# A change to a kernel

A Trainium2 kernel in raw Bass for eight cores. Each change is traced through the code before it is run; then its result is given, and at the end why.

## The inputs

From the reference program:

~~~python
D_MODEL = 1024
BATCH = 8
SEQ = 4096
DEPTH = 1
DEC_BATCH = 2
DEC_SEQ = 8192
GRID_W = 64
MIX_WIDTH = D_MODEL
ATTN_WIDTH = MIX_WIDTH // 2
FOURIER_WIDTH = MIX_WIDTH - ATTN_WIDTH
HEAD_DIM = 64
N_Q_HEADS = ATTN_WIDTH // HEAD_DIM
N_KV_HEADS = 2
GQA_GROUP = N_Q_HEADS // N_KV_HEADS
KV_WIDTH = N_KV_HEADS * HEAD_DIM
N_FOURIER_GROUPS = 4
FOURIER_GROUP_DIM = FOURIER_WIDTH // N_FOURIER_GROUPS
ROPE_THETA = 10000.0
Q_BLOCK = 128
EPS = 1e-6
SPLITS = [ATTN_WIDTH,
          ATTN_WIDTH + KV_WIDTH,
          ATTN_WIDTH + 2 * KV_WIDTH,
          2 * ATTN_WIDTH + 2 * KV_WIDTH,
          2 * ATTN_WIDTH + 2 * KV_WIDTH + FOURIER_WIDTH]
IN_WIDTH = 2 * ATTN_WIDTH + 2 * KV_WIDTH + 2 * FOURIER_WIDTH
def setup_inputs(seed: int = 0) -> dict:
    key = jax.random.key(seed)
    ks = jax.random.split(key, 10)
    f32 = jnp.float32
    x_prompt = jax.random.normal(ks[0], (BATCH, SEQ, D_MODEL), f32)
    x_sample = jax.random.normal(ks[1], (DEC_BATCH, DEC_SEQ, D_MODEL), f32)
    ln_w = 1.0 + 0.02 * jax.random.normal(ks[2], (DEPTH, D_MODEL), f32)
    w_in = jax.random.normal(ks[3], (DEPTH, D_MODEL, IN_WIDTH), f32) * D_MODEL ** -0.5
    q_norm = 1.0 + 0.02 * jax.random.normal(ks[4], (DEPTH, HEAD_DIM), f32)
    k_norm = 1.0 + 0.02 * jax.random.normal(ks[5], (DEPTH, HEAD_DIM), f32)
    w_fourier = jax.random.normal(ks[6], (DEPTH, N_FOURIER_GROUPS, FOURIER_GROUP_DIM, FOURIER_GROUP_DIM), f32) * FOURIER_GROUP_DIM ** -0.5
    b_fourier = 0.02 * jax.random.normal(ks[7], (DEPTH, N_FOURIER_GROUPS, FOURIER_GROUP_DIM), f32)
    w_out = jax.random.normal(ks[8], (DEPTH, MIX_WIDTH, D_MODEL), f32) * MIX_WIDTH ** -0.5
    final_norm = 1.0 + 0.02 * jax.random.normal(ks[9], (D_MODEL,), f32)
    return {"x_prompt": x_prompt, "x_sample": x_sample, "ln_w": ln_w, "w_in": w_in,
            "q_norm": q_norm, "k_norm": k_norm, "w_fourier": w_fourier, "b_fourier": b_fourier,
            "w_out": w_out, "final_norm": final_norm}
~~~

## The kernel

This version passes the check below. Parts that the changes do not touch are left out, as marked.

~~~python
import contextlib
import numpy as np
import ml_dtypes
import concourse.bass as bass
import concourse.mybir as mybir
from concourse.bass_utils import run_bass_kernel_spmd
F32 = mybir.dt.float32
BF16 = mybir.dt.bfloat16
AF = mybir.ActivationFunctionType
ALU = mybir.AluOpType
AX = mybir.AxisListType
bf = ml_dtypes.bfloat16
D = 1024
INW = 2304
EPS = 1e-6
N_CORES = 8
def rope_tab(tok):
    tok = np.asarray(tok)
    row = (tok // 64).astype(np.float32)
    col = (tok % 64).astype(np.float32)
    inv = (np.float32(10000.0) ** (-np.arange(0, 32, 2, dtype=np.float32) / np.float32(32))).astype(np.float32)
    ang = np.concatenate([row[..., None] * inv, col[..., None] * inv], axis=-1).astype(np.float32)
    return np.concatenate([np.cos(ang), np.sin(ang)], axis=-1).astype(np.float32)
def pair(J, c):
    return (0, J // 2) if c == 0 else (c, J - c)
def chunk_cols(J, c):
    a, b = pair(J, c)
    n = 128 // J
    if c:
        return [(a + m * J, ri) for m in range(n) for ri in (0, 1)]
    cols = [(0, 0), (64, 0)]
    for k in [m * J for m in range(1, n)] + [b + m * J for m in range(n)]:
        if k < 64:
            cols += [(k, 0), (k, 1)]
    return cols
def stage1_cols(J, chunks):
    p = np.arange(128)
    out = []
    for c in chunks:
        for k1, ri in chunk_cols(J, c):
            a = 2 * np.pi * p * k1 / 128.0
            out.append(-np.sin(a) if ri else np.cos(a))
    return np.stack(out, 1) / np.sqrt(128.0)
def stage2_mat(J, c, tiles):
    S = 128 * J
    j = np.asarray(tiles, np.int64)
    cols = chunk_cols(J, c)
    out = np.zeros((len(cols), J, 2, 2, 128))
    for t, jt in enumerate(pair(J, c)):
        for p in range(128):
            k = J * p + jt
            th = 2 * np.pi * ((j * k) % S) / S
            for ci, (k1, ri) in enumerate(cols):
                if k1 == k % 128:
                    s = 1.0
                elif (128 - k1) % 128 == k % 128:
                    s = -1.0
                else:
                    continue
                if ri == 0:
                    out[ci, :, 0, t, p] = np.cos(th)
                    out[ci, :, 1, t, p] = -np.sin(th)
                else:
                    out[ci, :, 0, t, p] = s * np.sin(th)
                    out[ci, :, 1, t, p] = s * np.cos(th)
    out = out.reshape(2, 128, 512) / np.sqrt(J)
    return out.transpose(1, 0, 2)
def cs_mats():
    c = np.arange(128)
    a = 2 * np.pi * np.outer(c, c) / 128.0
    return (np.cos(a) / np.sqrt(128.0)).astype(np.float32), (np.sin(a) / np.sqrt(128.0)).astype(np.float32)
NP, NS, NT, NOWN = 32, 64, 96, 48
NC_P, NCH = 16, 24
def is_p(T):
    return T < NP
def nkt(C):
    return NP if C < NC_P else NS
SIZES = (2, 2)
S_BASE = (0, SIZES[0])
ACC = sum(SIZES)
BG = list(range(ACC + 1, 8))
UNITS = [(C, hp, kt) for C in range(NCH) for hp in range(4) for kt in range(nkt(C))]
GROUPS = []
_k = 0
while _k < len(UNITS):
    _n = SIZES[len(GROUPS) % 2]
    GROUPS.append(UNITS[_k:_k + _n])
    _k += _n
NG = len(GROUPS)
GROUP_OF = {u: i for i, g in enumerate(GROUPS) for u in g}
COST = {"tr": 450, "kv": 870, "u": 865, "y1": 216, "kt": 110, "q": 865, "qt": 220, "ga": 865, "gf": 870,
        "fx": 432, "fo": 436, "yt": 220, "out": 865}
def pass1(lo, hi):
    first = [("st", lo), ("st", lo + 1), ("h", lo), ("st", lo + 2), ("h", lo + 1), ("tr", lo)]
    its = []
    for T in range(lo, hi):
        it = []
        if T % 2 == 0:
            it.append(("rk", T // 2))
        if T + 3 < hi:
            it.append(("st", T + 3))
        if T + 2 < hi:
            it.append(("h", T + 2))
        if T + 1 < hi:
            it.append(("tr", T + 1))
        it += [("kv", T), ("u", T, 0), ("u", T, 1)]
        K = T // 2
        if T % 2 and T - lo >= 3:
            it.append(("kt", K - 1))
        if T > lo:
            it.append(("y1", T - 1))
        if T % 2:
            it.append(("kq", K))
        elif T > lo:
            it.append(("kn", K - 1))
        its.append(it)
    K = (hi - 1) // 2
    last = [("y1", hi - 1), ("kn", K), ("kt", K)]
    return first, its, last
def pre_chunk(C):
    A = 2 * C
    return [("q", A, 0), ("q", A, 1), ("q", A + 1, 0), ("q", A + 1, 1)]
def window(C):
    B, N = 2 * (C - 1), 2 * (C + 1)
    prev, nxt = C > 0, C + 1 < NCH
    out = []
    def add(cond, *es):
        if cond:
            out.extend(es)
    add(C == 0, ("wc", 16), ("wc", 17), ("wc", 18), ("wc", 19), ("ga", 0, 0), ("ga", 0, 1), ("ga", 1, 0), ("ga", 1, 1))
    add(nxt, ("rq", N), ("rq", N + 1))
    add(True, ("yl", C))
    add(prev, ("yt", B))
    add(True, ("gf", C, 0, 0), ("gf", C, 0, 1))
    add(prev, ("yt", B + 1))
    add(True, ("gf", C, 1, 0), ("gf", C, 1, 1))
    add(nxt, ("hl", C + 1))
    add(True, ("fx", C, 0))
    add(prev, ("out", B, 0, 0), ("out", B, 0, 1))
    add(True, ("fx", C, 1))
    add(prev, ("out", B, 1, 0), ("out", B, 1, 1))
    add(True, ("fo", C, 0))
    add(prev, ("os", B))
    add(nxt, ("q", N, 0), ("q", N, 1))
    add(True, ("fx", C, 2))
    add(prev, ("of", B), ("out", B + 1, 0, 0), ("out", B + 1, 0, 1))
    add(nxt, ("qn", N))
    add(True, ("fx", C, 3))
    add(prev, ("out", B + 1, 1, 0), ("out", B + 1, 1, 1))
    add(True, ("fo", C, 1))
    add(prev, ("os", B + 1))
    add(nxt, ("q", N + 1, 0), ("q", N + 1, 1), ("ga", N, 0), ("ga", N, 1), ("qt", N))
    add(prev, ("of", B + 1))
    add(nxt, ("qn", N + 1), ("ga", N + 1, 0), ("ga", N + 1, 1), ("qt", N + 1))
    if C == 0:
        k = 20
        late = []
        for i, x in enumerate(out):
            late.append(x)
            if i > 12 and k < 28 and x[0] not in ("u", "q", "ga", "gf", "out"):
                late.append(("wc", k))
                k += 1
        out = late
        assert k == 28
    return out
def tail(C):
    B = 2 * C
    return [("yt", B), ("yt", B + 1), ("out", B, 0, 0), ("out", B, 0, 1), ("out", B, 1, 0), ("out", B, 1, 1), ("os", B),
            ("out", B + 1, 0, 0), ("out", B + 1, 0, 1), ("of", B), ("out", B + 1, 1, 0), ("out", B + 1, 1, 1), ("os", B + 1), ("of", B + 1)]
def cost(x):
    return COST.get(x[0], 0)
def merge(main, side):
    def frac(xs):
        tot = float(sum(cost(x) for x in xs)) or 1.0
        c, out = 0.0, []
        for x in xs:
            second = x[0] in ("u", "q", "ga", "gf", "out") and x[-1] == 1
            out.append((out[-1][0] if second else c / tot, x))
            c += cost(x)
        return out
    both = [(f, 0, n, x) for n, (f, x) in enumerate(frac(main))] + [(f, 1, n, x) for n, (f, x) in enumerate(frac(side))]
    both.sort()
    return [x for _, _, _, x in both]
def make_plan():
    plan = []
    first, its, last = pass1(0, NP)
    plan += first[:3] + [("wc", k) for k in range(8)] + first[3:]
    for T, it in enumerate(its):
        plan += it
        if 16 <= T < 24:
            plan.append(("wc", 8 + T - 16))
        if T == 2:
            plan.append(("hl", 0))
        if T == 20:
            plan += [("rq", 0), ("rq", 1)]
        if T == 26:
            plan += [("q", 0, 0), ("q", 0, 1)]
        if T == 27:
            plan += [("q", 1, 0), ("q", 1, 1), ("qn", 0)]
        if T == 28:
            plan += [("qn", 1)]
        if T == 30:
            plan += [("qt", 0), ("qt", 1)]
    plan += last
    side_first, side_its, side_last = pass1(NP, NT)
    side = side_first + [x for it in side_its for x in it] + side_last
    total = float(sum(cost(x) for x in side))
    sides = [[] for _ in range(NC_P)]
    c, w = 0.0, 0
    for x in side:
        if not (x[0] == "u" and x[2] == 1):
            w = min(NC_P - 1, int(c / total * (NC_P - 0.2)))
        sides[w].append(x)
        c += cost(x)
    bg = []
    for C in range(NCH):
        m = merge(window(C), sides[C]) if C < NC_P else window(C)
        lo, hi = GROUP_OF[C, 0, 0], GROUP_OF[C, 3, nkt(C) - 1]
        tot = float(sum(cost(x) for x in m))
        c, span = 0.0, hi - lo - 6
        at = {}
        for x in m:
            at.setdefault(lo + 3 + int(c / tot * span), []).append(x)
            c += cost(x)
        bg.append(at)
    for i in range(NG):
        plan.append(("A", i))
        for at in bg:
            plan += at.get(i, [])
    plan += tail(NCH - 1)
    return plan
def place_loads(plan, slots):
    first, last = {}, {}
    for n, x in enumerate(plan):
        if x[0] == "st":
            first["x", x[1]] = n
        elif x[0] == "h":
            last["x", x[1]] = n
        elif x[0] == "wc":
            first["w", x[1]] = last["w", x[1]] = n
        elif x[0] == "out" and x[2] == 0 and x[3] == 0:
            first["r", x[1]] = n
        elif x[0] == "of":
            last["r", x[1]] = n
    free = [(-1, s) for s in range(slots)]
    holder = [None] * slots
    at, slot, before = {}, {}, {}
# ... lines 248 to 255 left out
    out = [("xl", k) for k in at.get(-1, [])]
    for n, x in enumerate(plan):
        out.append(x)
        out += [("xl", k) for k in at.get(n, [])]
    return out, slot, before
NX = 4
PLAN, XSLOT, XBEFORE = place_loads(make_plan(), NX)
XVAL, STORED = {}, {}
# ... lines 264 to 273 left out
BANK, BEFORE, LAST_USE = {}, {}, {}
_n, _banks = 0, list(range(8))
for _x in PLAN:
    if _x[0] == "A" and len(_banks) == 8:
        PRE_USE = dict(LAST_USE)
# ... lines 279 to 291 left out
GATE = {}
# ... lines 293 to 297 left out
GATE_SEQ = {n: k for k, n in GATE.items()}
SEQ_OF_C = {}
# ... lines 300 to 316 left out
        return "gs", GATE[use] + 1
    if k == "fx":
        return "xT", 4 * use[1] + use[2] + 1
    if k == "fo":
        return "fo", 2 * (2 * use[1] + use[2]) + 2
    if k == "yt":
        return "yTa", use[1] + 1
    return "ra", 2 * use[1] + use[2] + 1
def build():
    nc = bass.Bass("TRN2", target_bir_lowering=False)
    def din(name, shape, dt=F32):
        return nc.dram_tensor(name, list(shape), dt, kind="ExternalInput").ap()
    xp_d, xs_d = din("xp", [NP, 128, D]), din("xs", [NS, 128, D])
    ln_w = din("ln_w", [D])
    w_in = din("w_in", [D, INW])
    q_norm = din("q_norm", [64])
    k_norm = din("k_norm", [64])
    w_f = din("w_f", [4, 128, 128])
    b_f = din("b_f", [4, 128])
    w_out = din("w_out", [D, D])
    fnorm = din("fnorm", [D])
    rk_d = din("rk", [NT // 2, 128, 2, 64])
    fm_d = din("fm", [128, 160], BF16)
    mt_d = din("mt", [NCH, 128, 2, 512], BF16)
    cc_d = din("cc", [128, 128])
    sc_d = din("sc", [128, 128])
    yp_d = nc.dram_tensor("yp", [NP, 128, D], F32, kind="ExternalOutput").ap()
    yo_d = nc.dram_tensor("yo", [16, 128, D], F32, kind="ExternalOutput").ap()
    hts = nc.dram_tensor("hts", [NOWN, 128, D], BF16, kind="Internal").ap()
    ysp = nc.dram_tensor("ysp", [128, NP, 512], BF16, kind="Internal").ap()
    yss = nc.dram_tensor("yss", [32, NS, 512], BF16, kind="Internal").ap()
    st = contextlib.ExitStack()
    ARENA_BYTES = 207 * 1024
    arena = st.enter_context(nc.sbuf_tensor("arena", [128, ARENA_BYTES // 4], F32))
    psum = st.enter_context(nc.psum_tensor("psum", [128, 4096], F32))
    off = [0]
    def get(shape, dt):
        n = int(np.prod(shape))
        size = (n * (4 if dt == F32 else 2) + 31) // 32 * 32
        a = arena[:, off[0] // 4:(off[0] + size) // 4]
        off[0] += size
        assert off[0] <= ARENA_BYTES, off[0]
        if dt != F32:
            a = a.bitcast(dt)
        a = a[:, 0:n]
        if len(shape) == 2:
            a = a.rearrange("p (a b) -> p a b", b=shape[1])
        elif len(shape) == 3:
            a = a.rearrange("p (a b c) -> p a b c", b=shape[1], c=shape[2])
        return a
    names = ("consts_in ident_ones ident nh vones qc_mm qc wc st sq1 ms rs h trm hT kvm kx vx um ue ym ye "
             "ksq kss kms krs kn kr ktm kT qzero qm qx qsq qss qms qrs qn qr qtm qT gam th gs gfm fxm xT fom fo "
             "qk ex pv rc y ytm yTa om ra bn osq oss oms ors yo").split()
    S = {n: st.enter_context(nc.semaphore(n)) for n in names}
    for n, k in (("x_in", NX), ("stored", NX), ("hs", 3), ("hl", 1), ("rk_in", 2), ("rq_in", 2), ("yw", 2), ("yl", 2)):
        for i in range(k):
            S[n, i] = st.enter_context(nc.semaphore("%s%d" % (n, i)))
    ident = get((128,), BF16)
    fm = get((160,), BF16)
    lnw_col = get((8,), F32)
    gq = get((64,), F32)
    gk = get((64,), F32)
    bfc = get((4,), F32)
    fn_bc = get((D,), F32)
    qc = get((4, 2, 128), BF16)
    nhalf = get((8,), F32)
    wkv = get((8, 256), BF16)
    wu = get((8, 512), BF16)
    wqa = get((8, 1024), BF16)
    wgf = get((8, 512), BF16)
    wo = get((8, 1024), BF16)
    kT = {0: get((NP * 128,), BF16), 1: get((NS * 128,), BF16)}
    vx = {0: get((NP, 2, 65), BF16), 1: get((NS, 2, 65), BF16)}
    xb = [get((D,), F32) for _ in range(NX)]
    hb = [get((D,), BF16) for _ in range(2)]
    hT = [get((8, 128), BF16) for _ in range(3)]
    stt_ = [get((16,), F32) for _ in range(4)]
    kxf = [get((256,), F32) for _ in range(2)]
    ksq = get((256,), F32)
    kta, ktb = get((128,), F32), get((128,), F32)
    kb = [get((256,), BF16) for _ in range(2)]
    kst = [get((12,), F32) for _ in range(2)]
    rkt = [get((2, 64), F32) for _ in range(2)]
    ub = [get((512,), BF16) for _ in range(2)]
    yb = [get((512,), BF16) for _ in range(2)]
    hTc = get((2, 8, 128), BF16)
    qxf = [get((512,), F32) for _ in range(2)]
    qsq = get((512,), F32)
    qta, qtb = get((256,), F32), get((256,), F32)
    qb = [get((512,), BF16) for _ in range(2)]
    qst = [get((24,), F32) for _ in range(2)]
    rqt = [get((64,), F32) for _ in range(2)]
    qT = [get((4, 512), BF16) for _ in range(2)]
    sga = [get((2, 512), BF16) for _ in range(2)]
    sgf = get((4, 256), BF16)
    th = get((512,), F32)
    pT = [get((512 * max(SIZES),), BF16) for _ in range(3)]
    yb2 = get((2, 512), BF16)
    yTa = get((4, 256), BF16)
    yTf = [get((4, 256), BF16) for _ in range(2)]
    mtb = [get((2, 512), BF16) for _ in range(2)]
    y1b = [get((2, 512), BF16) for _ in range(2)]
    xT = [get((512,), BF16) for _ in range(4)]
    rcp = get((4,), F32)
    ost = [get((16,), F32) for _ in range(2)]
    cc_t, sc_t = qsq[:, 0:128], qsq[:, 128:256]
    wf_t = qxf[0].rearrange("p (g d) -> p g d", g=4)
    def bank(i, n=1):
        return psum[:, 512 * i:512 * (i + n)]
    def acc(t, ab):
        return bank(ACC)[:, (t * 2 + ab) * 65:(t * 2 + ab + 1) * 65]
    def job(T):
        return 0 if T < NP else 1
    def x_tile(T):
        return xp_d[T] if T < NP else xs_d[T - NP]
    CONSTS = 16 * 11
    def pe(e):
        def free(use):
            b = BEFORE[use]
            if b is not None:
                e.wait_ge(S[freed(b)[0]], freed(b)[1])
            return bank(BANK[use])
        def scores(i):
            g = GROUPS[i]
            if i < 2:
                for b in range(S_BASE[i], S_BASE[i] + SIZES[i]):
                    if PRE_USE.get(b) is not None:
                        e.wait_ge(S[freed(PRE_USE[b])[0]], freed(PRE_USE[b])[1])
            else:
                e.wait_ge(S["ex"], i - 1)
            for n, (C, hp, kt) in enumerate(g):
                jb = 0 if C < NC_P else 1
                if hp == 0 and kt == 0:
                    e.wait_ge(S["qT"], 2 * C + 2)
                    e.wait_ge(S["kT"], (NP if jb == 0 else NT) // 2)
                ins = e.matmul(bank(S_BASE[i % 2] + n), kT[jb][:, kt * 128:(kt + 1) * 128], qT[C % 2][:, hp, :], start=True, stop=True)
            ins.then_inc(S["qk"], 1)
        def values(i):
            g = GROUPS[i]
            e.wait_ge(S["ex"], i + 1)
            for n, (C, hp, kt) in enumerate(g):
                jb = 0 if C < NC_P else 1
                if kt == 0:
                    H = 4 * C + hp
                    if H:
                        e.wait_ge(S["y"], H)
                    if hp == 0:
                        e.wait_ge(S["vx"], NP if jb == 0 else NT)
                    if H == 0 and PRE_USE.get(ACC) is not None:
                        e.wait_ge(S[freed(PRE_USE[ACC])[0]], freed(PRE_USE[ACC])[1])
                for t in range(2):
                    for ab in range(2):
                        o = n * 512 + ab * 256 + t * 128
                        ins = e.matmul(acc(t, ab), pT[i % 3][:, o:o + 128], vx[jb][:, kt, ab, :],
                                       start=(kt == 0 and t == 0 and ab == 0), stop=(kt == nkt(C) - 1), skip_group_check=True)
            ins.then_inc(S["pv"], 1)
        e.wait_ge(S["consts_in"], CONSTS)
        for g in range(4):
            for ri, cst in enumerate((cc_t, sc_t)):
                e.matmul(bank(g * 2 + ri)[:, 0:128], cst, wf_t[:, g, :], start=True, stop=True).then_inc(S["qc_mm"], 1)
        e.wait_ge(S["qc"], 8)
        e.wait_ge(S["ident"], 1)
        scored = 0
        for x in PLAN:
            k = x[0]
            if k == "A":
                i = x[1]
                while scored <= min(i + 2, NG - 1):
                    scores(scored)
                    scored += 1
                values(i)
            elif k == "tr":
                T = x[1]
                e.wait_ge(S["h"], T + 1)
                ps = free(x).bitcast(BF16)
                for kc in range(8):
                    ins = e.transpose(ps[:, kc * 128:(kc + 1) * 128], hb[T % 2][:, kc * 128:(kc + 1) * 128], ident)
                ins.then_inc(S["trm"], 1)
            elif k == "kv":
                T = x[1]
                e.wait_ge(S["hT"], T + 1)
                e.wait_ge(S["wc"], 8)
                ps = free(x)
                for kc in range(8):
                    ins = e.matmul(ps[:, 0:256], hT[T % 3][:, kc, :], wkv[:, kc, :], start=(kc == 0), stop=(kc == 7))
                ins.then_inc(S["kvm"], 1)
            elif k == "u":
                T, part = x[1:]
                ps = free(x[:2]) if part == 0 else bank(BANK[x[:2]])
                for kc in range(4 * part, 4 * part + 4):
                    ins = e.matmul(ps, hT[T % 3][:, kc, :], wu[:, kc, :], start=(kc == 0), stop=(kc == 7))
                if part == 1:
                    ins.then_inc(S["um"], 1)
            elif k == "y1":
                T = x[1]
                e.wait_ge(S["ue"], T + 1)
                ps = free(x)
                if T < NP:
                    e.matmul(ps, fm[:, 0:128], ub[T % 2], start=True, stop=True).then_inc(S["ym"], 1)
                else:
                    e.matmul(ps[0:32, :], fm[:, 128:160], ub[T % 2], start=True, stop=True).then_inc(S["ym"], 1)
            elif k == "kt":
                K = x[1]
                e.wait_ge(S["kr"], 6 * (K + 1))
                ps = free(x).bitcast(BF16)
                for tl in range(2):
                    ins = e.transpose(ps[:, tl * 128:(tl + 1) * 128], kb[K % 2][:, tl * 128:(tl + 1) * 128], ident)
                ins.then_inc(S["ktm"], 1)
            elif k == "q":
                A, part = x[1:]
                C, t = A // 2, A % 2
                ps = free(x[:2]) if part == 0 else bank(BANK[x[:2]])
                if part == 0:
                    e.wait_ge(S["hl", 0], 16 * (C + 1))
                    e.wait_ge(S["wc"], 16)
                for kc in range(4 * part, 4 * part + 4):
                    ins = e.matmul(ps, hTc[:, t, kc, :], wqa[:, kc, 0:512], start=(kc == 0), stop=(kc == 7))
                if part == 1:
                    ins.then_inc(S["qm"], 1)
            elif k == "qt":
                A = x[1]
                e.wait_ge(S["qr"], 6 * (A + 1))
                ps = free(x).bitcast(BF16)
                for hp in range(4):
                    ins = e.transpose(ps[:, hp * 128:(hp + 1) * 128], qb[A % 2][:, hp * 128:(hp + 1) * 128], ident)
                ins.then_inc(S["qtm"], 1)
            elif k == "ga":
                A, part = x[1:]
                ps = free(x[:2]) if part == 0 else bank(BANK[x[:2]])
                if part == 0:
                    e.wait_ge(S["hl", 0], 16 * (A // 2 + 1))
                for kc in range(4 * part, 4 * part + 4):
                    ins = e.matmul(ps, hTc[:, A % 2, kc, :], wqa[:, kc, 512:1024], start=(kc == 0), stop=(kc == 7))
                if part == 1:
                    ins.then_inc(S["gam"], 1)
            elif k == "gf":
                C, f, part = x[1:]
                ps = free(x[:3]) if part == 0 else bank(BANK[x[:3]])
                if part == 0:
                    e.wait_ge(S["hl", 0], 16 * (C + 1))
                    e.wait_ge(S["wc"], 20)
                fc = 2 * f + part
                for kc in range(8):
                    ins = e.matmul(ps[:, part * 256:(part + 1) * 256], wgf[:, kc, fc * 128:(fc + 1) * 128], hTc[:, :, kc, :],
                                   start=(kc == 0), stop=(kc == 7))
                if part == 1:
                    ins.then_inc(S["gfm"], 1)
            elif k == "fx":
                C, g = x[1:]
                if g == 0:
                    e.wait_ge(S["yl", C % 2], 32 * (C // 2 + 1))
                ps = free(x)
                for b in range(2):
                    ins = e.matmul(ps, y1b[C % 2][:, b, g * 128:(g + 1) * 128], mtb[C % 2][:, b, :], start=(b == 0), stop=(b == 1))
                ins.then_inc(S["fxm"], 1)
            elif k == "fo":
                C, f = x[1:]
                e.wait_ge(S["xT"], 4 * C + 2 * f + 2)
                ps = free(x)
                for gg in range(2):
                    g = 2 * f + gg
                    for ri in range(2):
                        ins = e.matmul(ps[:, gg * 256:(gg + 1) * 256], qc[:, g, ri, :], xT[g][:, ri * 256:(ri + 1) * 256],
                                       start=(ri == 0), stop=(ri == 1))
                ins.then_inc(S["fom"], 1)
            elif k == "yt":
                B = x[1]
                e.wait_ge(S["y"], 4 * (B // 2 + 1))
                ps = free(x).bitcast(BF16)
                for c4 in range(4):
                    ins = e.transpose(ps[:, c4 * 128:(c4 + 1) * 128], yb2[:, B % 2, c4 * 128:(c4 + 1) * 128], ident)
                ins.then_inc(S["ytm"], 1)
            elif k == "out":
                B, half, part = x[1:]
                C, t = B // 2, B % 2
                ps = free(x[:3]) if part == 0 else bank(BANK[x[:3]])
                if part == 0:
                    e.wait_ge(S["yTa"], B + 1)
                    e.wait_ge(S["wc"], 28)
                    src = yTa
                else:
                    e.wait_ge(S["fo"], 4 * C + 4)
                    src = yTf[C % 2]
                for c4 in range(4):
                    ins = e.matmul(ps, src[:, c4, t * 128:(t + 1) * 128], wo[:, 4 * part + c4, half * 512:(half + 1) * 512],
                                   start=(part == 0 and c4 == 0), stop=(part == 1 and c4 == 3))
                if part == 1:
                    ins.then_inc(S["om"], 1)
    def act(e):
        for x in PLAN:
            k = x[0]
            if k == "A":
                i = x[1]
                g = GROUPS[i]
                e.wait_ge(S["qk"], i + 1)
                if i >= 3:
                    e.wait_ge(S["pv"], i - 2)
                elif i == 0:
                    e.wait_ge(S["st"], NP)
                e.activation(pT[i % 3][:, 0:512 * len(g)], bank(S_BASE[i % 2], len(g)), AF.Exp, scale=0.125).then_inc(S["ex"], 1)
            elif k == "st" and x[1] < NP:
                T = x[1]
                e.wait_ge(S["x_in", XSLOT["x", T]], XVAL["x", T])
                if T >= 1:
                    e.wait_ge(S["st"], T)
                if T >= 4:
                    e.wait_ge(S["rs"], T - 3)
                e.activation(pT[0][:, 0:1024], xb[XSLOT["x", T]], AF.Square, accum_out=stt_[T % 4][:, 0:1]).then_inc(S["st"], 1)
            elif k == "kv" and x[1] < NP:
                T = x[1]
                K = T // 2
                ps = bank(BANK[x])
                e.wait_ge(S["kvm"], T + 1)
                if K >= 2:
                    e.wait_ge(S["kr"], 6 * (K - 1))
                e.activation(kxf[K % 2][:, (T % 2) * 128:(T % 2 + 1) * 128], ps[:, 0:128], AF.Copy).then_inc(S["kx"], 1)
                e.activation(vx[0][:, T, :, 0:64], ps[:, 128:256].rearrange("p (a d) -> p a d", a=2), AF.Copy).then_inc(S["vx"], 1)
            elif k == "u" and x[2] == 1 and x[1] < NP:
                T = x[1]
                e.wait_ge(S["um"], T + 1)
                if T >= 2:
                    e.wait_ge(S["ym"], T - 1)
                e.activation(ub[T % 2], bank(BANK[x[:2]]), AF.Copy).then_inc(S["ue"], 1)
            elif k == "y1" and x[1] < NP:
                T = x[1]
                e.wait_ge(S["ym"], T + 1)
                if T >= 2:
                    e.wait_ge(S["yw", T % 2], 16 * (T // 2))
                e.activation(yb[T % 2], bank(BANK[x]), AF.Copy).then_inc(S["ye"], 1)
            elif k == "ga" and x[2] == 1:
                A = x[1]
                n = GATE[x[:2]]
                e.wait_ge(S["gam"], A + 1)
                if n >= 1:
                    e.wait_ge(S["gs"], n)
                e.activation(th, bank(BANK[x[:2]]), AF.Tanh, scale=0.5).then_inc(S["th"], 1)
            elif k == "gf" and x[3] == 1:
                C, f = x[1:3]
                n = GATE[x[:3]]
                e.wait_ge(S["gfm"], 2 * C + f + 1)
                if n >= 1:
                    e.wait_ge(S["gs"], n)
                e.activation(th, bank(BANK[x[:3]]), AF.Tanh, scale=0.5).then_inc(S["th"], 1)
    def dve(e):
        e.wait_ge(S["consts_in"], CONSTS)
        for g in range(4):
            for ri in range(2):
                e.wait_ge(S["qc_mm"], g * 2 + ri + 1)
                e.tensor_copy(qc[:, g, ri, :], bank(g * 2 + ri)[:, 0:128]).then_inc(S["qc"], 1)
        def finalize(C, hp):
            H = 4 * C + hp
            e.wait_ge(S["pv"], GROUP_OF[C, hp, nkt(C) - 1] + 1)
            if H:
                e.wait_ge(S["y"], H)
            a4 = bank(ACC)[:, 0:260].rearrange("p (n d) -> p n d", d=65)
            e.reciprocal(rcp, a4[:, :, 64]).then_inc(S["rc"], 1)
            e.wait_ge(S["rc"], H + 1)
            if hp == 0:
                e.wait_ge(S["gs"], GATE["ga", 2 * C + 1] + 1)
                if C:
                    e.wait_ge(S["ytm"], 2 * C)
            for t in range(2):
                for ab in range(2):
                    c0 = ab * 256 + hp * 64
                    ins = e.scalar_tensor_tensor(yb2[:, t, c0:c0 + 64], acc(t, ab)[:, 0:64], rcp[:, t * 2 + ab:t * 2 + ab + 1],
                                                 sga[C % 2][:, t, c0:c0 + 64], ALU.mult, ALU.mult)
            ins.then_inc(S["y"], 1)
        for x in PLAN:
            k = x[0]
            if k == "A":
                for C, hp, kt in GROUPS[x[1]]:
                    if kt == nkt(C) - 1:
                        finalize(C, hp)
            elif k == "wc":
                w = x[1]
                src = xb[XSLOT["w", w]]
                e.wait_ge(S["x_in", XSLOT["w", w]], XVAL["w", w])
                if w < 8:
                    e.tensor_scalar(wkv[:, w, :], src[:, 0:256], lnw_col[:, w:w + 1], None, ALU.mult)
                    e.tensor_scalar(wu[:, w, :], src[:, 256:768], lnw_col[:, w:w + 1], None, ALU.mult).then_inc(S["wc"], 1)
                elif w < 16:
                    kc = w - 8
                    o = wqa[:, kc, 0:512].rearrange("p (hp ab d) -> p hp ab d", hp=4, ab=2)
                    i = src[:, 0:512].rearrange("p (ab hp d) -> p hp ab d", hp=4, ab=2)
                    e.tensor_scalar(o, i, lnw_col[:, kc:kc + 1], None, ALU.mult)
                    e.tensor_scalar(wqa[:, kc, 512:1024], src[:, 512:1024], lnw_col[:, kc:kc + 1], None, ALU.mult).then_inc(S["wc"], 1)
                elif w < 20:
                    kc = 2 * (w - 16)
                    e.tensor_scalar(wgf[:, kc, :], src[:, 0:512], lnw_col[:, kc:kc + 1], None, ALU.mult)
                    e.tensor_scalar(wgf[:, kc + 1, :], src[:, 512:1024], lnw_col[:, kc + 1:kc + 2], None, ALU.mult).then_inc(S["wc"], 1)
                else:
                    e.tensor_scalar(wo[:, w - 20, :], src, 0.5, None, ALU.mult).then_inc(S["wc"], 1)
            elif k == "st" and x[1] >= NP:
                T = x[1]
                n = T - NP
                s, xt = stt_[T % 4], xb[XSLOT["x", T]]
                e.wait_ge(S["x_in", XSLOT["x", T]], XVAL["x", T])
                e.wait_ge(S["rs"], T - 3)
                e.bn_stats(s[:, 4:10], xt[:, 0:512]).then_inc(S["bn"], 1)
                e.bn_stats(s[:, 10:16], xt[:, 512:1024]).then_inc(S["bn"], 1)
                e.wait_ge(S["bn"], 3 * n + 2)
                e.bn_aggr(s[:, 2:4], s[:, 4:16]).then_inc(S["bn"], 1)
                e.wait_ge(S["bn"], 3 * n + 3)
                e.scalar_tensor_tensor(s[:, 0:1], s[:, 2:3], s[:, 2:3], s[:, 3:4], ALU.mult, ALU.add).then_inc(S["st"], 1)
            elif k == "h":
                T = x[1]
                e.wait_ge(S["rs"], T + 1)
                if T >= 2:
                    e.wait_ge(S["trm"], T - 1)
                e.tensor_scalar(hb[T % 2], xb[XSLOT["x", T]], stt_[T % 4][:, 1:2], None, ALU.mult).then_inc(S["h"], 1)
            elif k == "tr":
                T = x[1]
                e.wait_ge(S["trm"], T + 1)
                if T >= 3:
                    e.wait_ge(S["um"], T - 2)
                    if T - 3 < NOWN:
                        e.wait_ge(S["hs", T % 3], 16 * ((T - 3) // 3 + 1))
                e.tensor_copy(hT[T % 3].rearrange("p a b -> p (a b)"), bank(BANK[x]).bitcast(BF16)).then_inc(S["hT"], 1)
            elif k == "kv" and x[1] >= NP:
                T = x[1]
                K = T // 2
                ps = bank(BANK[x])
                e.wait_ge(S["kvm"], T + 1)
                e.wait_ge(S["kr"], 6 * (K - 1))
                e.tensor_copy(kxf[K % 2][:, (T % 2) * 128:(T % 2 + 1) * 128], ps[:, 0:128]).then_inc(S["kx"], 1)
                e.tensor_copy(vx[1][:, T - NP, :, 0:64], ps[:, 128:256].rearrange("p (a d) -> p a d", a=2)).then_inc(S["vx"], 1)
            elif k == "kq":
                K = x[1]
                e.wait_ge(S["kx"], 2 * K + 2)
                if K:
                    e.wait_ge(S["kss"], K)
                if K >= 2:
                    e.wait_ge(S["krs"], K - 1)
                e.tensor_tensor(ksq, kxf[K % 2], kxf[K % 2], ALU.mult).then_inc(S["ksq"], 1)
                e.wait_ge(S["ksq"], K + 1)
                e.tensor_reduce(kst[K % 2][:, 0:4], ksq.rearrange("p (h d) -> p h d", d=64), AX.X, ALU.add).then_inc(S["kss"], 1)
            elif k == "kn":
                K = x[1]
                e.wait_ge(S["krs"], K + 1)
                for n in range(4):
                    hd = kxf[K % 2][:, n * 64:(n + 1) * 64]
                    ins = e.scalar_tensor_tensor(hd, hd, kst[K % 2][:, 8 + n:9 + n], gk, ALU.mult, ALU.mult)
                ins.then_inc(S["kn"], 1)
            elif k == "kt":
                K = x[1]
                jb = job(2 * K)
                c0 = (2 * K - (0 if jb == 0 else NP)) * 128
                e.wait_ge(S["ktm"], K + 1)
                e.tensor_copy(kT[jb][:, c0:c0 + 256], bank(BANK[x]).bitcast(BF16)[:, 0:256]).then_inc(S["kT"], 1)
            elif k == "u" and x[2] == 1 and x[1] >= NP:
                T = x[1]
                e.wait_ge(S["um"], T + 1)
                e.wait_ge(S["ym"], T - 1)
                e.tensor_copy(ub[T % 2], bank(BANK[x[:2]])).then_inc(S["ue"], 1)
            elif k == "y1" and x[1] >= NP:
                T = x[1]
                e.wait_ge(S["ym"], T + 1)
                e.wait_ge(S["yw", T % 2], 16 * (T // 2))
                e.tensor_copy(yb[T % 2][0:32, :], bank(BANK[x])[0:32, :]).then_inc(S["ye"], 1)
            elif k == "q" and x[2] == 1:
                A = x[1]
                e.wait_ge(S["qm"], A + 1)
                if A >= 2:
                    e.wait_ge(S["qr"], 6 * (A - 1))
                e.tensor_copy(qxf[A % 2], bank(BANK[x[:2]])).then_inc(S["qx"], 1)
                e.wait_ge(S["qx"], A + 1)
                if A:
                    e.wait_ge(S["qss"], A)
                e.tensor_tensor(qsq, qxf[A % 2], qxf[A % 2], ALU.mult).then_inc(S["qsq"], 1)
                e.wait_ge(S["qsq"], A + 1)
                if A >= 2:
                    e.wait_ge(S["qrs"], A - 1)
                e.tensor_reduce(qst[A % 2][:, 0:8], qsq.rearrange("p (h d) -> p h d", d=64), AX.X, ALU.add).then_inc(S["qss"], 1)
            elif k == "qn":
                A = x[1]
                e.wait_ge(S["qrs"], A + 1)
                for n in range(8):
                    hd = qxf[A % 2][:, n * 64:(n + 1) * 64]
                    ins = e.scalar_tensor_tensor(hd, hd, qst[A % 2][:, 16 + n:17 + n], gq, ALU.mult, ALU.mult)
                ins.then_inc(S["qn"], 1)
            elif k == "qt":
                A = x[1]
                C, t = A // 2, A % 2
                e.wait_ge(S["qtm"], A + 1)
                if A == 0:
                    e.wait_ge(S["qzero"], 2)
                if C >= 2 and t == 0:
                    e.wait_ge(S["qk"], GROUP_OF[C - 2, 3, nkt(C - 2) - 1] + 1)
                ps = bank(BANK[x]).bitcast(BF16)[:, 0:512].rearrange("p (h k) -> p h k", h=4)
                e.tensor_copy(qT[C % 2][0:64, :, t * 128:(t + 1) * 128], ps[0:64])
                e.tensor_copy(qT[C % 2][64:128, :, 256 + t * 128:256 + (t + 1) * 128], ps[64:128]).then_inc(S["qT"], 1)
            elif k == "ga" and x[2] == 1:
                A = x[1]
                C, t = A // 2, A % 2
                e.wait_ge(S["th"], GATE[x[:2]] + 1)
                if C >= 2 and t == 0:
                    e.wait_ge(S["y"], 4 * (C - 1))
                e.scalar_tensor_tensor(sga[C % 2][:, t, :], th, 1.0, bank(BANK[x[:2]]), ALU.add, ALU.mult).then_inc(S["gs"], 1)
            elif k == "gf" and x[3] == 1:
                C, f = x[1:3]
                e.wait_ge(S["th"], GATE[x[:3]] + 1)
                if C:
                    e.wait_ge(S["fo"], 2 * (2 * (C - 1) + f) + 2)
                e.scalar_tensor_tensor(sgf[:, 2 * f:2 * f + 2, :].rearrange("p a b -> p (a b)"), th, 1.0, bank(BANK[x[:3]]),
                                       ALU.add, ALU.mult).then_inc(S["gs"], 1)
            elif k == "fx":
                C, g = x[1:]
# ... lines 824 to 837 left out
            elif k == "yt":
                B = x[1]
# ... lines 840 to 851 left out
            elif k == "os":
                B = x[1]
# ... lines 854 to 863 left out
            elif k == "of":
                B = x[1]
# ... lines 866 to 887 left out
    def pool(e):
# ... lines 889 to 898 left out
        for x in PLAN:
            k = x[0]
            if k == "st":
                T = x[1]
# ... lines 903 to 909 left out
            elif k == "kq":
                K = x[1]
# ... lines 912 to 916 left out
            elif k == "kn":
                K = x[1]
# ... lines 919 to 924 left out
            elif k == "q" and x[2] == 1:
                A = x[1]
# ... lines 927 to 931 left out
            elif k == "qn":
                A = x[1]
# ... lines 934 to 939 left out
            elif k == "os":
                B = x[1]
# ... lines 942 to 946 left out
    def sp(e):
# ... lines 948 to 958 left out
        for x in PLAN:
# ... lines 960 to 992 left out
            elif k == "tr" and x[1] < NOWN:
                T = x[1]
                e.wait_ge(S["hT"], T + 1)
                e.dma_start(out=hts[T], in_=hT[T % 3].rearrange("p a b -> p (a b)")).then_inc(S["hs", T % 3], 16)
            elif k == "hl":
                C = x[1]
# ... lines 999 to 1005 left out
            elif k == "rk":
                K = x[1]
# ... lines 1008 to 1010 left out
            elif k == "rq":
                A = x[1]
# ... lines 1013 to 1015 left out
            elif k == "y1":
                T = x[1]
# ... lines 1018 to 1022 left out
            elif k == "yl":
                C = x[1]
# ... lines 1025 to 1033 left out
            elif k == "of":
                B = x[1]
# ... lines 1036 to 1050 left out
_NC = None
_CONST = None
def own_chunks(qr):
    return list(range(8 * qr, 8 * qr + 8))
def tile_order(J, chunks):
    own = [j for c in chunks for j in pair(J, c)]
    return own + [j for j in range(J) if j not in own]
def _consts():
# ... lines 1059 to 1063 left out
    def pairs(tiles, J):
        t = np.stack([rope_tab(J * p + j) for j in tiles])
        return t.reshape(len(tiles) // 2, 2, 128, 64).transpose(0, 2, 1, 3)
# ... lines 1067 to 1079 left out
    _CONST = c
    return c
def kernel(x_prompt, x_sample, ln_w, w_in, q_norm, k_norm, w_fourier, b_fourier, w_out, final_norm):
    global _NC
    if _NC is None:
        _NC = build()
# ... lines 1086 to 1118 left out
~~~

## The check

Each version is built for the chip and then run in the instruction-level simulator with its race detector on. The run must end, and the outputs must be finite and agree with the reference within bounds. A version can fail by a data race, a semaphore race, a deadlock, NaN or inf, wrong values, a read of memory that it has not written, or a refusal by the build. The simulator fills memory that was never written with NaN and refuses most reads of bytes that still belong to an earlier tile. The race detector takes semaphore waits and drains, with what follows from them, as order. Queue order serves between TensorE's matmuls and transposes, except in the row-tile case below; on another engine it does not order a compute instruction's write after an earlier compute instruction's read, whatever the distance. It also counts as data races, when nothing orders them, two engines on one PSUM bank and 32-partition quadrant, reads included; two matmuls from different row tiles of one tiling mode into one bank and quadrant; and two Pool instructions in which different Q7 cores both read or both write the same 16 partitions, the cores being counted from each operand's start partition. A wait on an engine's compute instruction covers its earlier compute instructions. Most reads of SBUF or PSUM bytes last written under another tensor's name are refused, padding included.

## Change 1, to the kernel above

~~~diff
--- before.py
+++ after.py
@@ -75,7 +75,7 @@
     return T < NP
 def nkt(C):
     return NP if C < NC_P else NS
-SIZES = (2, 2)
+SIZES = (3, 2)
 S_BASE = (0, SIZES[0])
 ACC = sum(SIZES)
 BG = list(range(ACC + 1, 8))
~~~

### Trace

1. The diff has one hunk: `SIZES = (2, 2)` becomes `(3, 2)`. By derivation, `S_BASE` becomes (0, 3), `ACC` moves from bank 4 to bank 5, `BG` shrinks to [6, 7], `GROUPS` alternate 3 and 2 units, `NG` and `GROUP_OF` change, and each `pT` grows from 1024 to 1536 bf16. The semaphores `qk`, `ex` and `pv` are indexed through these groups.

2. Groups by hand. `UNITS` has 16·4·32 + 8·4·64 = 4096 entries. Five units per pair of groups gives 819 pairs and one left over, so `NG` is 1639 and the last group (index 1638) holds one unit. `activation(pT[i % 3][:, 0:512 * len(g)], bank(S_BASE[i % 2], len(g)))` takes its length from the group, so the short last group is handled.

3. PSUM layout. Even groups take banks 0–2, odd groups 3–4, the accumulator takes 260 fp32 of bank 5, and background work takes 6 and 7. These are disjoint and total eight. Each score matmul writes 512 fp32, one whole bank, as the Trainium skill's PSUM page requires. ScalarE reads at most 1536 columns, inside the 4K PSUM free limit its ScalarE page gives.

4. Does the arena still hold? Summing `get` in order: 60576 bytes through `wo`, 110112 through `vx`, 126496 through `xb`, 151456 through `hTc`, 170592 through `qT`, 178784 through `th`. `pT` adds 3·3072 = 9216, giving 188000. Then `yb2` and `yTa` reach 192096, `yTf` 196192, `mtb` 200288, `y1b` 204384, `xT` 208480, and `rcp` with `ost` 208640. The limit is 207·1024 = 211968, so 3328 bytes remain and the assert holds.

5. Score bank reuse. `scores(i)` for i ≥ 2 waits `S["ex"]` ≥ i − 1, which is the exp of group i − 2, the previous user of the same banks. For i < 2 the loop over `S_BASE[i]` to `S_BASE[i] + SIZES[i]` now covers banks 0–2 and 3–4. For `pT`, the exp of group i waits `pv` ≥ i − 2, which covers group i − 3, the previous reader of `pT[i % 3]`. Both rotations survive unequal sizes.

6. Head boundaries. Every head has 32 or 64 key tiles, both even, so groups of two never straddled a head. With a period of five they do. Unit 31 is (0, 0, 31); pair 6 starts at unit 30, so group 12 holds units 30, 31, 32, namely (0,0,30), (0,0,31), (0,1,0). `GROUP_OF[0, 0, 31]` is therefore 12. Can `values(12)` finish?

7. On PE at `("A", 12)`, `scores` has run through group 14 and `values(12)` passes `ex` ≥ 13. Scores 13 and 14 need only `ex` 12 and 13, which need `pv` no later than 10. Units n = 0 and n = 1 are multiplied. At n = 2, `kt == 0` and H = 1, so `e.wait_ge(S["y"], H)` waits for `y` ≥ 1. The only increment of `pv` for this group is `ins.then_inc(S["pv"], 1)` after the loop, so `pv` stands at 12.

8. Who raises `y` to 1? Only `finalize(0, 0)` on DVE, reached at the same plan entry because group 12 contains kt 31. Its first wait is `e.wait_ge(S["pv"], GROUP_OF[C, hp, nkt(C) - 1] + 1)`, that is `pv` ≥ 13. That value needs the end of `values(12)`, which is held behind `y` ≥ 1. The cycle closes between PE and DVE, independent of timing; no other engine increments either semaphore in the printed lines.

9. Other places. The two-bank background rotation depends on left-out lines (279–291) and on `freed`, which is partly left out; no printed line shows a collision there. `free` waits on the previous use, and both halves of `q`, `ga`, `gf`, `out` name one bank through the same key. In `make_plan`, chunk 0 spans groups 0 to 51, so `span` is 45, still positive. The `Square` scratch `pT[0][:, 0:1024]` fits in the wider tile, and group 0's exp waits `S["st"]` ≥ `NP`. Nothing earlier than group 12 shows a race.

10. Weighing: space, bank sizes and exp rotation close. The straddling group 12 makes PE wait for `y` 1 while DVE waits for `pv` 13, on every schedule, in the first chunk. The forecast is a run that stops with PE and DVE blocked on each other.

Verdict before the run: it deadlocks (chance of passing: 2 in 100).

### Result

The version deadlocked.

~~~text
DeadlockException: Deadlock detected!
simulate(): machine quiescent with 5 timeline(s) still parked — deadlock:
  Core 0: PE waits for DVE, DVE waits for PE.
  Core 0: PE is stuck at I-1464 (EventSemaphore, just before kernel.py:470): y (Sem153) is 0 and must be >= 1. DVE I-37830 (TensorScalarPtr, kernel.py:681) would add 1, but comes 7 instructions after I-37823, where DVE is stuck; 95 more instructions would add to it.
  Core 0: DVE is stuck at I-37823 (EventSemaphore, just before kernel.py:672): pv (Sem151) is 12 and must be >= 13. PE I-1468 (Matmult, kernel.py:470) would add 1, but comes 4 instructions after I-1464, where PE is stuck; 1626 more instructions would add to it.
  Core 0: PL is stuck at I-43683 (EventSemaphore, just before kernel.py:907): st (Sem108) is 36 and must be >= 37. DVE I-37840 (TensorScalarPtr, kernel.py:720) would add 1, but comes 17 instructions after I-37823, where DVE is stuck; 59 more instructions would add to it.
  Core 0: ACT is stuck at I-32071 (EventSemaphore, just before kernel.py:659): gfm (Sem144) is 0 and must be >= 1. PE I-1516 (Matmult, kernel.py:560) would add 1, but comes 52 instructions after I-1464, where PE is stuck; 47 more instructions would add to it.
  Core 0: SP is stuck at I-45826 (EventSemaphore, just before kernel.py:992): h (Sem112) is 35 and must be >= 36. DVE I-37843 (TensorScalarPtr, kernel.py:726) would add 1, but comes 20 instructions after I-37823, where DVE is stuck; 60 more instructions would add to it.
~~~

## Trying a fix

Steps 6 to 8 found this: PE stands before `y` >= 1 (value 0) inside `values(12)`, and DVE before `pv` >= 13 (value 12) in `finalize(0, 0)`. PL, ACT and SP are parked behind those two. A repair must end each group at its head's last unit; the sizes stay (3, 2).

~~~diff
--- before.py
+++ after.py
@@ -85,6 +85,6 @@
 while _k < len(UNITS):
     _n = SIZES[len(GROUPS) % 2]
-    GROUPS.append(UNITS[_k:_k + _n])
-    _k += _n
+    GROUPS.append([u for u in UNITS[_k:_k + _n] if u[:2] == UNITS[_k][:2]])
+    _k += len(GROUPS[-1])
 NG = len(GROUPS)
 GROUP_OF = {u: i for i, g in enumerate(GROUPS) for u in g}
~~~

Heads of 32 units take 13 groups and heads of 64 take 26, so `NG` becomes 1664 and no group waits for `y` in its middle. Slots still go by group parity, a short group uses only the first banks of its slot, and `GROUP_OF` gives each head a group of its own. Chunk 0 keeps a span of 45. The remaining risk is a hidden fault in the two-bank background rotation, whose lines are partly left out; plan order speaks against one. Chance of passing: 90 in 100.

The patched version passed the check.

The patched version passed, so the short groups and the two background banks hold together in the simulator; it was not run on a chip. The patch cures the fault: no group crosses a head. It costs some full groups at head ends: 1664 groups instead of 1639. Of the 64 heads of 32 units, those that start on an even group end with two units in a slot of three, and the others end with a full pair; each of the 32 heads of 64 units ends with one unit in a slot of two. "A repair must end each group at its head's last unit" is too strict: raising `pv` at a head's last unit inside the group, with the waits for `pv` recounted, would also break the cycle. "`GROUP_OF` gives each head a group of its own" should read that no group is shared between heads, since each head has 13 or 26. "Chunk 0 keeps a span of 45" is false: the failing version had 44, and the patch makes it 45.

## Why change 1 failed

The rule comes from the code, a wait cycle: a count raised only at a group's end cannot release a wait inside that group.

With `SIZES = (2, 2)` the same lines were protected by even head lengths: no group crossed a head, so `kt == 0` came only at a group's first unit.

A chip would hang too: the Trainium skill's hang-debugging page lists unsatisfiable waits as a cause (not run).

The trace in hindsight. The forecast was right, and steps 6 to 8 decided it. The message's 12 + 1 + 1626 increments of `pv` match the 1639 groups of step 2.

Step 9 is false in "chunk 0 spans groups 0 to 51, so `span` is 45": unit 127 is the third of pair 25, in group 50, so `span` is 44, still positive.

The arena total of step 4 recounts to 208640 of 211968 bytes. Step 9 left the two-bank background rotation open because its lines are left out; the failing run stops too early to settle it, but the patched version keeps those two banks and passes.

To carry over. When a change alters the batch size of work items, check whether a batch can now cross a boundary at which the producer waits for the consumer, while the consumer waits for a count raised only at the batch's end.
